# A change to a kernel

A Trainium2 kernel in Tile. Each change is traced through the code before it is run; then its result is given, and at the end why.

## The inputs

From the reference program:

~~~python
D_MODEL = 1024
BATCH = 1
SEQ = 512
DEPTH = 2
DEC_BATCH = 8
DEC_SEQ = 4
PAST_LEN = 4096
PAGE_SIZE = 128
N_A_LAYERS = DEPTH // 2
N_B_LAYERS = DEPTH - N_A_LAYERS
POOL_WINDOWS = (2, 4, 8, 16)
N_POOL_GROUPS = len(POOL_WINDOWS)
POOL_WIDTH = D_MODEL
POOL_GROUP = POOL_WIDTH // N_POOL_GROUPS
POOL_BUF = max(POOL_WINDOWS) - 1
MLA_HEADS = 8
QK_NOPE = 128
QK_ROPE = 64
V_HEAD = 128
KV_RANK = 256
Q_RANK = 384
MLA_WIDTH = MLA_HEADS * V_HEAD
MLA_SCALE = (QK_NOPE + QK_ROPE) ** -0.5
ROPE_THETA = 10000.0
Q_BLOCK = 128
MEM_TOKENS = 256
MEM_HEADS = 4
MEM_HEAD_DIM = 128
MEM_WIDTH = MEM_HEADS * MEM_HEAD_DIM
MEM_SCALE = MEM_HEAD_DIM ** -0.5
IN_A = 2 * POOL_WIDTH + 2 * MEM_WIDTH
IN_B = Q_RANK + MLA_WIDTH + 2 * MEM_WIDTH
OUT_W = POOL_WIDTH + MEM_WIDTH
EPS = 1e-6
kernel_name = 'yoco_pool_mla_memory_decoder'
~~~

The reference program's inputs, by name, type and shape:

~~~text
x_prompt: float32 [1, 512, 1024]
x_sample: float32 [8, 4, 1024]
state_pool: float32 [1, 8, 15, 1024]
cache_ckv: float32 [320, 128, 256]
cache_krope: float32 [320, 128, 64]
cache_mem_k: float32 [2, 8, 256, 4, 128]
cache_mem_v: float32 [2, 8, 256, 4, 128]
page_table: int32 [8, 32]
mem_prompt: float32 [1, 256, 1024]
g_norm: float32 [2, 1024]
w_in_a: float32 [1, 1024, 3072]
w_pool_grp: float32 [1, 4, 256, 256]
pool_scale: float32 [1, 1024]
w_in_b: float32 [1, 1024, 2432]
g_q_latent: float32 [1, 384]
w_q_up: float32 [1, 384, 1536]
g_kv_in: float32 [1024]
w_kv_down: float32 [1024, 320]
g_kv_latent: float32 [256]
w_k_up: float32 [256, 8, 128]
w_v_up: float32 [256, 8, 128]
g_mem: float32 [2, 1024]
w_mem_k: float32 [2, 1024, 512]
w_mem_v: float32 [2, 1024, 512]
w_out: float32 [2, 1536, 1024]
g_final: float32 [1024]
~~~

## The kernel

This version passes the check below. Parts that the changes do not touch are left out, as marked.

~~~python
from contextlib import ExitStack
import concourse.bass as bass
import concourse.tile as tile
from concourse import mybir
from concourse._compat import with_exitstack
F32 = mybir.dt.float32
F32R = mybir.dt.float32r
U32 = mybir.dt.uint32
I32 = mybir.dt.int32
AF = mybir.ActivationFunctionType
ALU = mybir.AluOpType
AX = mybir.AxisListType
P = 128
D = 1024
KD = 8
SEQ = 512
NB = 8
NT = 4
NS = NB * NT
N = SEQ + NS
HALF = N // 2
EPS = 1e-6
MEM_SCALE = 128 ** -0.5
MLA_SCALE = 192 ** -0.5
PAD = 15
ULEN = PAD + SEQ + NB * (PAD + NT)
SOFF = PAD + SEQ
C_ID, C_MASK, C_JSUM, C_SEL = 0, 128, 256, 384
C_NCOS, C_NSIN, C_IFIX, C_MOD, C_TMASK, C_ALL = 416, 448, 480, 544, 545, 549
@with_exitstack
def trunk_kernel(ctx: ExitStack, tc: tile.TileContext, A, O):
    nc = tc.nc
    PSUM = bass.MemoryType.PSUM
    count = [0]
    def nm(s):
        count[0] += 1
        return f"{s}{count[0]}"
    class Pool:
        def __init__(self, name, side, **tags):
            self.cm = tc.tile_pool(name=nm(name), bufs=1, side=side, reuse_waits="tile")
            self.p = self.cm.__enter__()
            self.tags = tags
        def __call__(self, tag, dt=F32, n=None):
            size, bufs = self.tags[tag]
            t = self.p.tile([P, size], dt, tag=tag, name=nm(tag), bufs=bufs)
            return t if n is None else t[:, :n]
        def close(self):
            self.cm.__exit__(None, None, None)
    class Banks:
        def __init__(self, **tags):
            self.cm = tc.tile_pool(name=nm("ps"), bufs=1, space=PSUM, reuse_waits="tile")
            self.p = self.cm.__enter__()
            self.tags = tags
        def __call__(self, tag):
            return self.p.tile([P, 512], F32, tag=tag, name=nm(tag), bufs=self.tags[tag])
        def close(self):
            self.cm.__exit__(None, None, None)
    def fr(ap):
        return ap.bitcast(F32)
    turn = [0]
    def evac(out, src):
        turn[0] += 1
        if turn[0] % 2:
            nc.scalar.copy(out, src)
        else:
            nc.vector.tensor_copy(out, src)
    def split(h, l, src, eng=None):
        nc.scalar.copy(h, src)
        (eng or nc.vector).tensor_tensor(out=l, in0=src, in1=fr(h), op=ALU.subtract)
        return h, l
    def mm3(out, wh, wl, xh, xl, start, stop):
        nc.tensor.matmul(out, lhsT=wh, rhs=xh, start=start, stop=False)
        nc.tensor.matmul(out, lhsT=wh, rhs=xl, start=False, stop=False)
        nc.tensor.matmul(out, lhsT=wl, rhs=xh, start=False, stop=stop)
    const_cm = tc.tile_pool(name="const", bufs=1, side="left")
    const = const_cm.__enter__()
    small = Pool("small", "left", s=(16, 24))
    pr = Pool("pr", "left", r=(N, 1))
    pt = Pool("pt", "left", t=(N, 4))
    pw = Pool("pw", "left", wr=(D, 3), wh=(D, 2), wl=(D, 2))
    ph = Pool("ph", "left", h=(N, 16))
    px = Pool("px", "left", x=(N, 8))
    ps_ = Banks(pa=4, tr=3, ac=1)
    def cst(shape, dt=F32):
        return const.tile(shape, dt, name=nm("c"))
    def st(n):
        return small("s", n=n)
    cp = cst([P, C_ALL])
    nc.gpsimd.dma_start(cp, A["c_pack"])
    ident = cp[:, C_ID : C_ID + P]
    cmask = cp[:, C_MASK : C_MASK + P]
    jsum = cp[:, C_JSUM : C_JSUM + P]
    sel = cp[:, C_SEL : C_SEL + NS]
    ncos = cp[:, C_NCOS : C_NCOS + 32]
    nsin = cp[:, C_NSIN : C_NSIN + 32]
    ifix = cp[:, C_IFIX : C_IFIX + 64].rearrange("p (g c) -> p g c", g=4)
    ones = cst([P, 1])
    nc.gpsimd.memset(ones, 1.0)
    mhalf = cst([P, 16])
    nc.gpsimd.memset(mhalf, -0.5)
    def transpose(out, in_, k=P):
        nc.tensor.transpose(out, in_, ident[:k, :k])
    G_N, G_KV, G_M, G_PS, G_CKV, G_Q, NG = 0, 16, 24, 40, 48, 50, 53
    gT = cst([P, NG])
    nc.sync.dma_start(gT, A["gains"])
    xT = [px("x") for _ in range(KD)]
    first = [pw("wr") for _ in range(2)]
    for k in range(KD):
        nc.sync.dma_start(xT[k], A["x_T"][k])
        if k < 2:
            nc.sync.dma_start(first[k].rearrange("p (k c) -> p k c", k=KD), A["w_in_a"][20 + k])
    def gain(base, k):
        return gT[:, base + k : base + k + 1]
    def rstd_cols(ssq, n, rows, width, r=None):
        v = st(n)
        nc.vector.tensor_scalar(
            out=v[:rows], in0=ssq[:rows], scalar1=1.0 / width, scalar2=EPS, op0=ALU.mult, op1=ALU.add
        )
        r = st(n) if r is None else r
        nc.gpsimd.tensor_tensor(out=r[:rows], in0=v[:rows], in1=mhalf[:rows, :n], op=ALU.pow)
        return r
    def spread(r, bc):
        ps = ps_("tr")
        for j in range(4):
            transpose(ps[:, j * P : (j + 1) * P], r[:, j : j + 1].broadcast_to([P, P]))
        nc.vector.tensor_copy(bc[:, :SEQ], ps)
        ps = ps_("tr")
        transpose(ps[:, :NS], r[:NS, 4:5].broadcast_to([NS, P]), NS)
        nc.vector.tensor_copy(bc[:, SEQ:], ps[:, :NS])
        return bc
    def rstd_from_T(tiles, width, bc):
        acc = pt("t")
        for i, t in enumerate(tiles):
            if i == 0:
# ... lines 135 to 139 left out
        ps = ps_("tr")
# ... lines 141 to 147 left out
        return spread(rstd_cols(s, 5, P, width), bc)
    def normed(base, also={}, do=None):
        out = []
        for k in range(KD):
            if k in also:
                do(*also[k])
            h, l = ph("h", F32R), ph("h", F32R)
            nc.scalar.activation(h, xT[k], AF.Copy, scale=gain(base, k))
            nc.vector.scalar_tensor_tensor(
                out=l, in0=xT[k], scalar=gain(base, k), in1=fr(h), op0=ALU.mult, op1=ALU.subtract
            )
            out.append((h, l))
        return out
    def load_w(src, k, c):
        t = pw("wr")
        v = t[:, : k * c].rearrange("p (k c) -> p k c", k=k)
        nc.sync.dma_start(v, src)
        return t, v
    def split_w(t, k, c, eng=None):
        n = k * c
        h, l = split(pw("wh", F32R, n), pw("wl", F32R, n), t[:, :n], eng)
        return h.rearrange("p (k c) -> p k c", k=k), l.rearrange("p (k c) -> p k c", k=k)
    def products(ps, half, wh, wl, c, xs, ks):
        o = half * HALF
        n = len(ks)
        for i, k in enumerate(ks):
            h, l = xs[k]
            mm3(
                ps, wh[:, i, c], wl[:, i, c], h[:, o : o + HALF], l[:, o : o + HALF], i == 0, i == n - 1
            )
    def proj(wh, wl, c0, cn, xs, ks, done):
        for half in range(2):
            ps = ps_("pa")
            products(ps[:cn, :HALF], half, wh, wl, slice(c0, c0 + cn), xs, ks)
            done(half, ps)
    def unit(w, xs, f, z, part):
        t, v = load_w(w[f], KD, P)
        wh, wl = split_w(t, KD, P, nc.gpsimd)
        proj(wh, wl, 0, P, xs, range(KD), lambda half, ps: part(z, half, ps))
        return z
    def scaled(out, half, ps, bc, scale=None, rows=P):
        o = half * HALF
        if scale is None:
            nc.vector.tensor_tensor(
                out=out[:rows, o : o + HALF], in0=ps[:rows, :HALF], in1=bc[:rows, o : o + HALF], op=ALU.mult
            )
        else:
            nc.vector.scalar_tensor_tensor(
                out=out[:rows, o : o + HALF],
                in0=ps[:rows, :HALF],
                scalar=scale,
                in1=bc[:rows, o : o + HALF],
                op0=ALU.mult,
                op1=ALU.mult,
            )
    def gate_part(z, half, ps):
        o = half * HALF
        scaled(z, half, ps, rstd, 0.5)
        th = pt("t")
        nc.scalar.activation(th[:, :HALF], z[:, o : o + HALF], AF.Tanh)
        nc.vector.scalar_tensor_tensor(
            out=z[:, o : o + HALF],
            in0=th[:, :HALF],
            scalar=1.0,
            in1=z[:, o : o + HALF],
            op0=ALU.add,
            op1=ALU.mult,
        )
    def gate_unit(w, xs, f, z):
        return unit(w, xs, f, z, gate_part)
    memr = cst([P, 2])
    def mem_project(l, kvp):
        mp = Pool("mp", "right", x=(2048, 1), mh=(256, 3), ml=(256, 3), k=(D, 2))
        x = mp("x")
        nc.sync.dma_start(x, A["mem_T"])
        xv = x.rearrange("p (k t) -> p k t", k=KD)
        if l == 0:
            acc = pt("t", n=512)
            nc.scalar.activation(acc, x[:, :512], AF.Square)
            for i in range(1, 4):
                tmp = pt("t", n=512)
                nc.scalar.activation(tmp, x[:, i * 512 : (i + 1) * 512], AF.Square)
                nc.vector.tensor_tensor(out=acc, in0=acc, in1=tmp, op=ALU.add)
            nc.vector.tensor_tensor(out=acc[:, :256], in0=acc[:, :256], in1=acc[:, 256:], op=ALU.add)
            ps = ps_("tr")
            for m in range(2):
                nc.tensor.matmul(ps[:, m : m + 1], lhsT=acc[:, m * P : (m + 1) * P], rhs=ones, start=True, stop=True)
            s = st(2)
            nc.vector.tensor_copy(s, ps[:, :2])
            rstd_cols(s, 2, P, D, memr)
        pts = {(w, m): ps_("pa") for w in "kv" for m in range(2)}
        for s in range(4):
            hl = []
# ... lines 241 to 287 left out
        return res
    def mem_scores(ma, h, qh, ql, kv):
        kh, kl = kv[:2]
        es = []
# ... lines 292 to 306 left out
        return es
    def mem_values(ma, h, es, kv, gate):
        vh, vl = kv[2:]
        po = ps_("pa")
        for m in range(2):
            ps = ps_("tr")
            for i in range(4):
                transpose(ps[:, i * P : (i + 1) * P], es[i // 2][:, i % 2, m * P : (m + 1) * P])
            th, tl = ma("p", F32R), ma("p", F32R)
            split(th, tl, ps)
            c = slice(h * P, (h + 1) * P)
            mm3(po, vh[:, m, c], vl[:, m, c], th, tl, m == 0, m == 1)
        nc.vector.tensor_tensor(out=gate[:, :SEQ], in0=po, in1=gate[:, :SEQ], op=ALU.mult)
    def spread_view(z):
        return z.rearrange("p (h b c) -> p h b c", h=4, c=36)[:, :, :, :NT]
    def mem_sample(l, zp, qz, gates, between):
        ss = ps_("ac")
        for b in range(NB):
            t = zp("cs")
            nc.sync.dma_start(t, A["mem_kT"][l, b].rearrange("p h m -> p (h m)"))
            for h in range(4):
                nc.tensor.matmul(
                    ss[h * NS : (h + 1) * NS, :256],
                    lhsT=qz[:, h * 288 + b * NS : h * 288 + (b + 1) * NS],
                    rhs=t[:, h * 256 : (h + 1) * 256],
                    start=b == 0,
                    stop=b == NB - 1,
                )
        nx, sm, rs = st(1), st(1), st(1)
        nc.vector.tensor_reduce(out=nx, in_=ss[:, :256], axis=AX.X, op=ALU.max, negate=True)
        e = zp("e")
        nc.scalar.activation(e[:, :256], ss[:, :256], AF.Exp, bias=nx, accum_out=sm)
        nc.vector.reciprocal(out=rs, in_=sm)
        nc.vector.tensor_scalar_mul(e[:, :256], e[:, :256], rs)
        ps = ps_("tr")
        for m in range(2):
            transpose(ps[:, m * P : (m + 1) * P], e[:, m * P : (m + 1) * P])
        ptz = []
        for m in range(2):
            z = zp("z")
            nc.gpsimd.memset(z, 0.0)
            nc.vector.tensor_copy(
                spread_view(z), ps[:, m * P : (m + 1) * P].rearrange("p (h b t) -> p h b t", h=4, b=NB)
            )
            ptz.append(z)
        between()
        os_ = ps_("ac")
        for b in range(NB):
            t = zp("cs")
            vv = t.rearrange("p (m f) -> p m f", m=2)
            nc.sync.dma_start(vv, A["cache_mem_v"][l, b].rearrange("(m p) h c -> p m (h c)", p=P))
            for m in range(2):
                for h in range(4):
                    nc.tensor.matmul(
                        os_[h * NS : (h + 1) * NS, :P],
                        lhsT=ptz[m][:, h * 288 + b * NS : h * 288 + (b + 1) * NS],
                        rhs=vv[:, m, h * P : (h + 1) * P],
                        start=b == 0 and m == 0,
                        stop=b == NB - 1 and m == 1,
                    )
        o = zp("e")
        nc.vector.tensor_copy(o[:, :P], os_[:, :P])
        ps = ps_("tr")
        transpose(ps[:, :P], o[:, :P])
        for h in range(4):
            nc.vector.tensor_tensor(
                out=gates[h][:, SEQ:], in0=ps[:, h * NS : (h + 1) * NS], in1=gates[h][:, SEQ:], op=ALU.mult
            )
    def mem_branch(w, xs, f0, l, gates, between):
        kvp = Pool("kvp", "right", kh=(D, 1), kl=(D, 1), vh=(D, 1), vl=(D, 1))
        kv = mem_project(l, kvp)
        zp = Pool("zp", "right", z=(1152, 3), e=(512, 3), p=(512, 4), q=(512, 4), cs=(D, 4))
        qz = zp("z")
        nc.gpsimd.memset(qz, 0.0)
        def q_unit(i):
            def part(q, half, ps):
                o = half * HALF
                n = HALF if half == 0 else SEQ - HALF
                nc.vector.scalar_tensor_tensor(
                    out=q[:, o : o + n],
                    in0=ps[:, :n],
                    scalar=MEM_SCALE,
                    in1=rstd[:, o : o + n],
                    op0=ALU.mult,
                    op1=ALU.mult,
                )
                if half:
                    nc.vector.scalar_tensor_tensor(
                        out=spread_view(qz)[:, i],
                        in0=ps[:, n:HALF].rearrange("p (b t) -> p b t", b=NB),
                        scalar=MEM_SCALE,
                        in1=rstd[:, SEQ:].rearrange("p (b t) -> p b t", b=NB),
                        op0=ALU.mult,
                        op1=ALU.mult,
                    )
            q = unit(w, xs, f0 + i, zp("q"), part)
            return split(zp("q", F32R), zp("q", F32R), q)
        q = q_unit(0)
        between(0)
        for i in range(4):
            es = mem_scores(zp, i, *q, kv)
            if i < 3:
                q = q_unit(i + 1)
                mem_values(zp, i, es, kv, gates[i])
                between(i + 1)
        def rest():
            mem_values(zp, 3, es, kv, gates[3])
            between(4)
        mem_sample(l, zp, qz, gates, rest)
        zp.close()
        kvp.close()
    wa = A["w_in_a"]
    pg = Pool("pg", "right", g=(N, 13))
    gm, gt = [], [None] * 8
    w0 = Pool("w0", "right", h=(D, 2), l=(D, 2))
    fw = [(w0("h", F32R), w0("l", F32R)) for _ in range(2)]
    def first_w(i, part):
        c = slice(part * 512, part * 512 + 512)
        split(fw[i][0][:, c], fw[i][1][:, c], first[i][:, c])
    hx = normed(G_N, {0: (0, 0), 1: (1, 0), 3: (0, 1), 4: (1, 1)}, first_w)
    fps = [(ps_("pa"), ps_("pa")) for _ in range(2)]
    for k in range(KD):
        for i in range(2):
            wh, wl = (t.rearrange("p (k c) -> p k c", k=KD) for t in fw[i])
            for half in range(2):
                o = half * HALF
                h, l = hx[k]
                mm3(
                    fps[i][half][:, :HALF],
# ... lines 436 to 441 left out
                )
    t, v = load_w(wa[22], KD, P)
    wh, wl = split_w(t, KD, P)
    fps.append((ps_("tr"), ps_("ac")))
    for half in range(2):
        products(fps[2][half][:, :HALF], half, wh, wl, slice(0, P), hx, range(KD))
    w0.close()
    rstd = rstd_from_T(xT, D, pr("r"))
    for i in range(3):
        gm.append(pg("g"))
        for half in range(2):
            gate_part(gm[i], half, fps[i][half])
    def gate_a(f):
        gt[f] = gate_unit(wa, hx, 8 + f, pg("g"))
    for i in range(3, 4):
        gm.append(gate_unit(wa, hx, 20 + i, pg("g")))
    mem_branch(wa, hx, 16, 0, gm, lambda i: gate_a((6, 7, 4, 5, 2)[i]))
    up = Pool(
        "up", "right", sp=(KD * NB * PAD, 1), us=(PAD + NB * PAD, 2), wg=(512, 2), wh=(512, 2), wl=(512, 2),
        u=(ULEN, 3), v=(ULEN, 3), x=(N, 6),
    )
    sp = up("sp")
    nc.sync.dma_start(sp, A["state_T"])
    def pool_unit(g, i, xs):
        w = 2 << g
        def part(u, half, ps):
            if half == 0:
                nc.gpsimd.memset(u[:, :PAD], 0.0)
                nc.vector.tensor_tensor(out=u[:, PAD : PAD + HALF], in0=ps[:, :HALF], in1=rstd[:, :HALF], op=ALU.mult)
                return
            n = SEQ - HALF
            nc.vector.tensor_tensor(out=u[:, PAD + HALF : SOFF], in0=ps[:, :n], in1=rstd[:, HALF:SEQ], op=ALU.mult)
            nc.vector.tensor_tensor(
                out=u[:, SOFF:].rearrange("p (b s) -> p b s", b=NB)[:, :, PAD:],
                in0=ps[:, n:HALF].rearrange("p (b t) -> p b t", b=NB),
                in1=rstd[:, SEQ:].rearrange("p (b t) -> p b t", b=NB),
                op=ALU.mult,
            )
        f = 2 * g + i
        u = unit(wa, hx, f, up("u"), part)
        su = u[:, SOFF:].rearrange("p (b s) -> p b s", b=NB)
        c = slice(f * NB * PAD, (f + 1) * NB * PAD)
        nc.gpsimd.tensor_copy(su[:, :, :PAD], sp[:, c].rearrange("p (b s) -> p b s", b=NB))
        us = up("us")
        nc.scalar.copy(us[:, :PAD], u[:, SEQ : SEQ + PAD])
        nc.scalar.copy(us[:, PAD:].rearrange("p (b s) -> p b s", b=NB), su[:, :, NT:])
        nc.gpsimd.dma_start(O["pool_T"][f], us)
        cur = u
        for e in range(g + 1):
            d = 1 << e
            nx = up("v")
            lo = 2 * d - 1
            nc.vector.tensor_tensor(out=nx[:, lo:], in0=cur[:, lo:], in1=cur[:, lo - d : ULEN - d], op=ALU.add)
            cur = nx
        nc.vector.tensor_tensor(out=cur[:, PAD : PAD + 16], in0=cur[:, PAD : PAD + 16], in1=ifix[:, g, :], op=ALU.mult)
        p = pt("t")
        nc.vector.scalar_tensor_tensor(
            out=p[:, :SEQ], in0=cur[:, PAD:SOFF], scalar=1.0 / w, in1=u[:, PAD:SOFF], op0=ALU.mult, op1=ALU.subtract
        )
        nc.vector.scalar_tensor_tensor(
            out=p[:, SEQ:].rearrange("p (b t) -> p b t", b=NB),
            in0=cur[:, SOFF:].rearrange("p (b s) -> p b s", b=NB)[:, :, PAD:],
            scalar=1.0 / w,
            in1=su[:, :, PAD:],
            op0=ALU.mult,
            op1=ALU.subtract,
        )
        xs.append(split(up("x", F32R), up("x", F32R), p))
    def pool_mixed(g, xs):
        tg = up("wg")
        nc.sync.dma_start(
            tg.rearrange("p (k d) -> p k d", k=2), A["w_pool_grp"][0, g].rearrange("(k p) d -> p k d", p=P)
        )
        wgh, wgl = split(up("wh", F32R), up("wl", F32R), tg)
        wgh = wgh.rearrange("p (k d) -> p k d", k=2)
        wgl = wgl.rearrange("p (k d) -> p k d", k=2)
        for i in range(2):
            f = 2 * g + i
            def done(half, ps):
                o = half * HALF
                nc.vector.scalar_tensor_tensor(
                    out=gt[f][:, o : o + HALF],
                    in0=ps[:, :HALF],
                    scalar=gain(G_PS, f),
                    in1=gt[f][:, o : o + HALF],
                    op0=ALU.mult,
                    op1=ALU.mult,
                )
            proj(wgh, wgl, i * P, P, xs, range(2), done)
    pooled = {g: [] for g in range(4)}
    for g, f in ((3, 3), (2, 0), (1, 1), (0, None)):
        pool_unit(g, 0, pooled[g])
        pool_unit(g, 1, pooled[g])
        if f is not None:
            gate_a(f)
        pool_mixed(g, pooled[g])
    up.close()
    gh = Pool("gh", "right", h=(N, 12))
    order = [8, 9, 10, 11, 6, 7, 4, 5, 2, 3, 0, 1]
    mixed = {}
    for k in order:
        mixed[k] = split(gh("h", F32R), pg("g", F32R), gm[k - 8] if k >= 8 else gt[k])
    wo = A["w_out_a"]
    for f in range(KD):
        pts = [ps_("pa"), ps_("pa")]
        for s in range(2):
            t = pw("wr")
            nc.sync.dma_start(t[:, :768], wo[f, s].rearrange("p k c -> p (k c)"))
            wh, wl = split_w(t, 6, P, nc.gpsimd)
            for half in range(2):
                o = half * HALF
# ... lines 553 to 580 left out
        wh, wl = split_w(t, KD, c)
        out = ck[f] if f < 2 else kr0
        proj(wh, wl, 0, c, hk, range(KD), lambda half, ps: scaled(out, half, ps, rstd, rows=c))
    hx = normed(G_N + KD)
    dram = ctx.enter_context(tc.tile_pool(name="dram", bufs=1, space=bass.MemoryType.DRAM))
    x1d = dram.tile([4, P, D], F32, name="x1d")
# ... lines 587 to 596 left out
    ps = ps_("tr")
# ... lines 598 to 614 left out
    def rope_T(x, rows, n, tab, tmp):
        cosT, sinT = tab
        sw, y = tmp(), tmp()
        for r in range(0, rows, 64):
            nc.scalar.copy(sw[r : r + 32, :n], x[r + 32 : r + 64, :n])
            nc.vector.tensor_copy(sw[r + 32 : r + 64, :n], x[r : r + 32, :n])
        nc.vector.tensor_tensor(out=sw[:rows, :n], in0=sw[:rows, :n], in1=sinT[:rows, :n], op=ALU.mult)
        nc.vector.tensor_tensor(out=y[:rows, :n], in0=x[:rows, :n], in1=cosT[:rows, :n], op=ALU.mult)
        nc.vector.tensor_tensor(out=y[:rows, :n], in0=y[:rows, :n], in1=sw[:rows, :n], op=ALU.add)
        return y
# ... lines 625 to 628 left out
    kr = rope_T(kr0, 64, N, tab, lambda: rp("y"))
# ... lines 630 to 633 left out
    ps = ps_("tr")
# ... lines 635 to 638 left out
    krT_s = cst([64, NS])
# ... lines 640 to 644 left out
    for r in (0, 64):
        nc.scalar.copy(kkh[r : r + 64, :SEQ], kr[:64, :SEQ])
    for r in (0, 64):
        nc.vector.tensor_tensor(out=kkl[r : r + 64, :SEQ], in0=kr[:64, :SEQ], in1=fr(kkh)[:64, :SEQ], op=ALU.subtract)
    rp.close()
    wb = A["w_in_b"]
    cq = []
    for f in range(3):
        cq.append(unit(wb, hx, f, cr("c"), lambda z, half, ps: scaled(z, half, ps, rstd)))
    rq = rstd_from_T(cq, 384, pc("r"))
    cqs = cst([P, 3, NS])
    cqx = []
    for k in range(3):
        nc.vector.tensor_scalar_mul(cq[k], cq[k], gain(G_Q, k))
        nc.vector.tensor_copy(cqs[:, k, :], cq[k][:, SEQ:])
        cqx.append(split(pc("c", F32R), pc("c", F32R), cq[k][:, :SEQ]))
    cr.close()
    pg = Pool("pg", "right", g=(N, 9))
    pm = Pool("pm", "right", g=(N, 4))
    QT = cst([P, 2, NB, NS])
    Qr = [cst([P, NB, NS]) for i in range(2)]
    for i in range(2):
        nc.gpsimd.memset(Qr[i], 0.0)
    def sample_q():
        sq = Pool("sq", "left", a=(512, 4), w=(2048, 1), wq=(1536, 2))
        ps = ps_("ac")
        for k in range(3):
            t = sq("wq")
            nc.sync.dma_start(t.rearrange("p (f c) -> p f c", f=12), A["w_q"][:, :, k, :])
            for j in range(4):
                nc.tensor.matmul(
                    ps[j * NS : (j + 1) * NS, :384],
                    lhsT=cqs[:, k, :],
# ... lines 678 to 682 left out
        nc.vector.tensor_copy(
            rq4[:, :P].rearrange("p (j t) -> p j t", j=4), rq[:, SEQ:].unsqueeze(1).broadcast_to([P, 4, NS])
        )
        pc_ = ps_("tr")
# ... lines 687 to 696 left out
        rv = r[:, :128].rearrange("p (h c) -> p h c", h=2)
        cb = ncos.unsqueeze(1).broadcast_to([P, 2, 32])
        sb = nsin.unsqueeze(1).broadcast_to([P, 2, 32])
        nc.vector.tensor_tensor(out=t1, in0=x1, in1=cb, op=ALU.mult)
        nc.vector.tensor_tensor(out=t2, in0=x2, in1=sb, op=ALU.mult)
        nc.vector.tensor_tensor(out=rv[:, :, :32], in0=t1, in1=t2, op=ALU.subtract)
        nc.vector.tensor_tensor(out=t1, in0=x1, in1=sb, op=ALU.mult)
        nc.vector.tensor_tensor(out=t2, in0=x2, in1=cb, op=ALU.mult)
        nc.vector.tensor_tensor(out=rv[:, :, 32:], in0=t1, in1=t2, op=ALU.add)
        ps = ps_("tr")
        for hh in range(2):
            transpose(ps[:, hh * P : (hh + 1) * P], q[:, hh * P : (hh + 1) * P])
        transpose(ps[:, 256:384], r[:, :P])
        qn = sq("a")
        nc.vector.tensor_copy(qn[:, :256], ps[:, :256])
        for par in range(2):
            dst = Qr[par][64 * par : 64 * par + 64].rearrange("p b (j h t) -> p j b h t", j=4, h=2)
            for hh in range(2):
                nc.vector.tensor_copy(
                    dst[:, :, :, hh, :],
                    ps[64 * hh : 64 * hh + 64, 256:384].rearrange("p (j b t) -> p j b t", j=4, b=NB),
                )
        v = []
        for k in range(2):
            t = pw("wr")
            nc.sync.dma_start(t, A["w_k_up"][k * P : (k + 1) * P].rearrange("p h c -> p (h c)"))
            v.append(t)
        wv = sq("w").rearrange("p (h c) -> p h c", h=8)
        for h0 in range(0, 8, 2):
            ps = ps_("tr")
            pv = ps.rearrange("p (h c) -> p h c", h=2)
            for hh in range(2):
                for k in range(2):
                    transpose(pv[:, hh, k * P : (k + 1) * P], v[k][:, (h0 + hh) * P : (h0 + hh + 1) * P])
            evac(wv[:, h0 : h0 + 2, :], pv)
        ps = ps_("ac")
        for hh in range(2):
            for j in range(4):
# ... lines 735 to 743 left out
        ps = ps_("tr")
        for i in range(4):
            transpose(ps[:, i * P : (i + 1) * P], ql[:, i * P : (i + 1) * P])
        for hh in range(2):
            for k in range(2):
                c = (hh * 2 + k) * P
                nc.vector.tensor_copy(
                    QT[:, k].rearrange("p b (j h t) -> p j b h t", j=4, h=2)[:, :, :, hh, :],
                    ps[:, c : c + P].rearrange("p (j b t) -> p j b t", j=4, b=NB),
                )
        sq.close()
    sample_q()
    gt = [None] * 8
    def gate_b(f):
        gt[f] = gate_unit(wb, hx, 3 + f, pg("g"))
    gm = [gate_unit(wb, hx, 15 + i, pm("g")) for i in range(4)]
    mem_branch(wb, hx, 11, 1, gm, gate_b)
    gs = cst([P, 12, NS])
    gmd = dram.tile([4, P, SEQ], F32, name="gmd")
    for h in range(4):
        nc.gpsimd.tensor_copy(gs[:, 8 + h, :], gm[h][:, SEQ:])
        nc.gpsimd.dma_start(gmd[h], gm[h][:, :SEQ])
    pm.close()
    ps_.close()
    ps_ = Banks(pa=2, tr=4, ac=2)
    pro = Pool("pro", "right", kr=(512, 4), kt=(512, 5), rt=(512, 3), os=(2048, 1), c=(96, 3))
    nats = Pool("nats", "right", nat=(2048, 4))
    pt_i = cst([P, 32], I32)
    nc.sync.dma_start(pt_i, A["page_rows"].unsqueeze(1).broadcast_to([8, 16, 32]))
    idx = cst([P, 32], U32)
    nc.vector.tensor_scalar(
        out=idx, in0=pt_i, scalar1=16.0, scalar2=cp[:, C_MOD : C_MOD + 1], op0=ALU.mult, op1=ALU.add
    )
    ckv_rows = A["cache_ckv"].rearrange("n (r s) c -> (n r) (s c)", s=8)
    kr_rows = A["cache_krope"].rearrange("n (r s) c -> (n r) (s c)", s=8)
    stats_m = cst([P, NB])
    stats_s = cst([P, NB])
    ostore = pro("os").rearrange("p (b c) -> p b c", b=NB)
    part_of = {}
    def round_scores(b, r):
        nat, krt = [], []
        for hr in range(2):
            col = b * 4 + r * 2 + hr
            off = bass.IndirectOffsetOnAxis(ap=idx[:, col : col + 1], axis=0)
            t, tr = nats("nat"), pro("kr")
            nc.gpsimd.indirect_dma_start(out=t, out_offset=None, in_=ckv_rows, in_offset=off)
            nc.gpsimd.indirect_dma_start(out=tr, out_offset=None, in_=kr_rows, in_offset=off)
            nat.append(t.rearrange("p (s c) -> p s c", s=8))
            krt.append(tr)
        ss = ps_("ac")
        for ih in range(2):
            kt = {}
            for k in range(2):
                for hr in range(2):
                    ps = ps_("tr")
                    for par in range(2):
                        for i in range(2):
                            c = (par * 2 + i) * P
                            transpose(ps[:, c : c + P], nat[hr][:, 4 * ih + 2 * i + par, k * P : (k + 1) * P])
                    x = pro("kt")
                    evac(x, ps)
                    kt[hr, k] = x
            ps = ps_("tr")
            for hr in range(2):
                for i in range(2):
                    c = (hr * 2 + i) * P
                    transpose(ps[:, c : c + P], krt[hr][:, (2 * ih + i) * P : (2 * ih + i + 1) * P])
            xr = pro("kt")
            evac(xr, ps)
            o = ss[:, ih * 256 : (ih + 1) * 256]
            for k in range(3):
                for j in range(4):
                    hr, par = j // 2, j % 2
                    if k < 2:
                        lhsT, rhs = QT[:, k, b, :], kt[hr, k][:, par * 256 : (par + 1) * 256]
                    else:
                        lhsT, rhs = Qr[par][:, b, :], xr[:, hr * 256 : (hr + 1) * 256]
                    nc.tensor.matmul(o[j * NS : (j + 1) * NS, :], lhsT=lhsT, rhs=rhs, start=k == 0, stop=k == 2)
        nx, sm = st(1), st(1)
        nc.vector.tensor_reduce(out=nx, in_=ss, axis=AX.X, op=ALU.max, negate=True)
        e = pro("rt")
        nc.scalar.activation(e, ss, AF.Exp, bias=nx, accum_out=sm)
        return b, r, nat, e, nx, sm
    def round_values(b, r, nat, e, nx, sm):
        ps = ps_("tr")
        for i in range(4):
            transpose(ps[:, i * P : (i + 1) * P], e[:, i * P : (i + 1) * P])
        pT = pro("rt")
        evac(pT, ps)
        po = ps_("ac")
        for i in range(4):
            for j in range(4):
                hr, par = j // 2, j % 2
                nc.tensor.matmul(
                    po[j * NS : (j + 1) * NS, :256],
                    lhsT=pT[:, i * P + j * NS : i * P + (j + 1) * NS],
                    rhs=nat[hr][:, 2 * i + par, :],
                    start=i == 0,
                    stop=i == 3,
# ... lines 843 to 863 left out
    def step():
        if going:
            round_values(*going.pop())
        if rounds:
            going.append(round_scores(*rounds.pop(0)))
# ... lines 869 to 880 left out
    def pair_weights(src, j):
        t = pat("wu")
        nc.sync.dma_start(
            t.rearrange("p (k c) -> p k c", k=2),
            src[:, 2 * j : 2 * j + 2, :].rearrange("(k p) h c -> p k (h c)", p=P),
        )
        h, l = split(pat("wuh", F32R), pat("wul", F32R), t)
        return h.rearrange("p (k c) -> p k c", k=2), l.rearrange("p (k c) -> p k c", k=2)
    def values(j):
        wh, wl = pair_weights(A["w_v_up"], j)
# ... lines 891 to 901 left out
    def q_proj(f, out):
        t = pat("qw")
        nc.sync.dma_start(t, A["w_q"][:, f].rearrange("p k c -> p (k c)"))
        qh, ql = split(pat("qh", F32R), pat("ql", F32R), t)
        ps = ps_("pa")
        for k in range(3):
            c = slice(k * P, (k + 1) * P)
            mm3(ps, qh[:, c], ql[:, c], cqx[k][0], cqx[k][1], k == 0, k == 2)
        nc.vector.scalar_tensor_tensor(
            out=out, in0=ps, scalar=MLA_SCALE, in1=rq[:, :SEQ], op0=ALU.mult, op1=ALU.mult
        )
        return out
# ... lines 914 to 926 left out
    def head_inputs(h, wk):
        hh = h % 2
        c2 = slice(hh * P, (hh + 1) * P)
        q = q_proj(3 * (h // 2) + hh, pat("q"))
        qh, ql = split(pat("q", F32R), pat("q", F32R), q)
        ps = ps_("pa")
        for k in range(2):
            mm3(ps, wk[0][:, k, c2], wk[1][:, k, c2], ckx[k][0], ckx[k][1], k == 0, k == 1)
        kh, kl = split(pat("kx", F32R), pat("kx", F32R), ps)
        return qh, ql, kh, kl
    def head_scores(qr, qh, ql, kh, kl):
        es = []
# ... lines 939 to 953 left out
        return es
    def head_values(h, es, vx, gate):
        c2 = slice(h % 2 * P, (h % 2 + 1) * P)
        po = ps_("pa")
        for j in range(4):
            n = (4 - j) * P
            ps = ps_("tr")
            for i in range(j, 4):
                transpose(ps[:, (i - j) * P : (i - j + 1) * P], es[i][:, j * P : (j + 1) * P])
            th, tl = pat("p", F32R), pat("p", F32R)
            split(th[:, :n], tl[:, :n], ps[:, :n])
            mm3(po[:, j * P :], vx[0][:, j, c2], vx[1][:, j, c2], th[:, :n], tl[:, :n], j == 0, j == 3)
        nc.vector.tensor_tensor(out=gate[:, :SEQ], in0=po, in1=gate[:, :SEQ], op=ALU.mult)
    def combine():
        ps = ps_("tr")
        sv = ps[:NS, :NS].rearrange("p (b t) -> p b t", b=NB)
        for b in range(NB):
            for k in range(2):
                nc.tensor.matmul(
                    sv[:, b, :], lhsT=QT[:, k, b, :], rhs=ckT_s[:, k, b * NT : (b + 1) * NT], start=k == 0, stop=False
                )
            nc.tensor.matmul(
                sv[:, b, :], lhsT=Qr[0][:64, b, :], rhs=krT_s[:, b * NT : (b + 1) * NT], start=False, stop=True
            )
        w = pro("c")
        tail = w[:NS, :NS].rearrange("p (b t) -> p b t", b=NB)
        nc.vector.tensor_tensor(
            out=tail,
            in0=sv,
            in1=cp[:NS, C_TMASK : C_TMASK + NT].unsqueeze(1).broadcast_to([NS, NB, NT]),
            op=ALU.add,
        )
        tst = w[:NS, 64:80]
        nc.vector.tensor_reduce(out=tst[:, :NB], in_=tail, axis=AX.X, op=ALU.max, negate=True)
        nc.vector.tensor_tensor(out=tail, in0=tail, in1=tst[:, :NB].unsqueeze(2).broadcast_to([NS, NB, NT]), op=ALU.add)
        nc.scalar.activation(w[:NS, :NS], w[:NS, :NS], AF.Exp)
        nc.vector.tensor_reduce(out=tst[:, NB:], in_=tail, axis=AX.X, op=ALU.add)
        L = P + NS
        ps = ps_("tr")
# ... lines 993 to 995 left out
        transpose(ps[:NB, L + P : 2 * L], tst[:, NB:], NS)
        ms = pro("kt")
        nc.vector.tensor_copy(ms[:NB, : 2 * L], ps[:NB, : 2 * L])
        m, s = ms[:NB, :L], ms[:NB, L : 2 * L]
# ... lines 1000 to 1009 left out
        ps = ps_("tr")
# ... lines 1011 to 1030 left out
        ps = ps_("tr")
# ... lines 1032 to 1051 left out
        on = pro("kt")
        nc.vector.tensor_copy(on, po)
        ps = ps_("tr")
# ... lines 1055 to 1086 left out
        ps = ps_("tr")
# ... lines 1088 to 1108 left out
        es = head_scores(qr[h % 2], *x)
# ... lines 1110 to 1142 left out
    def prepare(fh, s):
        wp = fin if fh and s >= 2 else fw
        ks = order[s]
        t = wp("wr")
        v = t.rearrange("p (k c) -> p k c", k=2)
        nc.sync.dma_start(
            v, wo[ks[0] * P : (ks[0] + 2) * P, fh * 512 : (fh + 1) * 512].rearrange("(k p) c -> p k c", p=P)
        )
        wh, wl = split(wp("wh", F32R), wp("wl", F32R), t, nc.gpsimd)
        return v, wh.rearrange("p (k c) -> p k c", k=2), wl.rearrange("p (k c) -> p k c", k=2)
    prepared = [prepare(*slabs.pop(0))]
    for fh in range(2):
# ... lines 1155 to 1157 left out
        def run(j):
            c = slice(j * P, (j + 1) * P)
            for s, wh, wl in ready:
                for i, k in enumerate(order[s]):
                    h, l = mixed[k]
                    mm3(pts[j], h[:, c], l[:, c], wh[:, i, :], wl[:, i, :], s == 0 and i == 0, s == 5 and i == 1)
# ... lines 1164 to 1198 left out
        for j in range(4):
            xf = x1n[j][:, f]
            nc.vector.tensor_tensor(out=xf, in0=pts[j], in1=xf, op=ALU.add)
            nc.scalar.activation(fin("j"), xf, AF.Square, accum_out=ssq[:, 2 * j + fh : 2 * j + fh + 1])
            nc.vector.tensor_tensor(out=xf, in0=xf, in1=gfin[:, f], op=ALU.mult)
            if fh:
                sq = st(1)
                nc.vector.tensor_tensor(
                    out=sq, in0=ssq[:, 2 * j : 2 * j + 1], in1=ssq[:, 2 * j + 1 : 2 * j + 2], op=ALU.add
                )
                r = rstd_cols(sq, 1, P, D)
                nc.scalar.activation(x1n[j][:, :512], x1n[j][:, :512], AF.Copy, scale=r)
                nc.sync.dma_start(O["y_p"][0, j * P : (j + 1) * P, :512], x1n[j][:, :512])
                nc.vector.tensor_scalar_mul(xf, xf, r)
                nc.sync.dma_start(O["y_p"][0, j * P : (j + 1) * P, 512:], xf)
    for p in (fw, pro, pg, pc, fin, pt, pr, small):
        p.close()
    const_cm.__exit__(None, None, None)
    ps_.close()
_INS = [
    "cache_ckv", "cache_krope", "cache_mem_v", "w_pool_grp", "w_kv_down", "w_k_up", "w_v_up",
    "w_mem_k", "w_mem_v", "g_final",
]
_OUTS = [
    ("y_p", (1, 512, 1024)),
    ("y_s", (8, 4, 1024)),
    ("pool_T", (KD, P, PAD + NB * PAD)),
    ("ckv_T", (2, P, N)),
    ("kr_T", (64, N)),
    ("mem_k", (2, 1, 256, 4, 128)),
    ("mem_v", (2, 1, 256, 4, 128)),
]
def _layouts(a):
    import numpy as np
    c = np.ascontiguousarray
    x = np.concatenate([a["x_prompt"][0], a["x_sample"].reshape(NS, D)], axis=0)
    gains = [a["g_norm"].reshape(-1), a["g_kv_in"], a["g_mem"].reshape(-1), a["pool_scale"][0], a["g_kv_latent"]]
    gains = np.concatenate(gains + [a["g_q_latent"][0]])
    order = [8, 9, 10, 11, 6, 7, 4, 5, 2, 3, 0, 1]
    wo = a["w_out"][0].reshape(12, P, KD, P)[order].reshape(2, 6, P, KD, P)
    wq = a["w_q_up"][0].reshape(3, P, 4, 2, 192)
    nope = wq[..., :128].transpose(2, 3, 1, 0, 4)
    rope = wq[..., 128:].transpose(2, 1, 0, 3, 4).reshape(4, 1, P, 3, P)
    return {
        "x_T": c(x.T.reshape(KD, P, N)),
        "gains": c(gains.reshape(-1, P).T),
        "mem_T": c(a["mem_prompt"][0].T.reshape(KD, P, 256).transpose(1, 0, 2).reshape(P, KD * 256)),
        "state_T": c(
            a["state_pool"][0].reshape(NB * PAD, KD, P).transpose(2, 1, 0).reshape(P, KD * NB * PAD)
        ),
        "mem_kT": c(a["cache_mem_k"].transpose(0, 1, 4, 3, 2)),
        "w_in_a": c(a["w_in_a"][0].reshape(KD, P, -1, P).transpose(2, 1, 0, 3)),
        "w_in_b": c(a["w_in_b"][0].reshape(KD, P, -1, P).transpose(2, 1, 0, 3)),
        "w_out_a": c(wo.transpose(3, 0, 2, 1, 4)),
        "w_out_b": c(a["w_out"][1]),
        "w_q": c(np.concatenate([nope, rope], axis=1).reshape(12, P, 3, P).transpose(1, 0, 2, 3)),
        "page_rows": c(a["page_table"].reshape(NB, 4, 8).transpose(2, 0, 1).reshape(8, 32)),
    }
def _constants():
    import numpy as np
    f32 = np.float32
    pack = np.zeros((P, C_ALL), f32)
    p = np.arange(P)
    pack[:, C_ID : C_ID + P] = np.eye(P, dtype=f32)
    pack[:, C_MASK : C_MASK + P] = np.where(p[None, :] <= p[:, None], 0.0, -1e30)
    pack[:, C_JSUM : C_JSUM + P] = p[None, :] % NS == p[:, None] % NS
    pack[:, C_SEL : C_SEL + NS] = np.arange(NS)[None, :] == p[:, None] % NS
    inv = (10000.0 ** (-np.arange(32) / 32)).astype(f32)
    pos = np.concatenate([np.arange(SEQ), 4096 + np.arange(NS) % NT]).astype(f32)
    ang = inv[:, None] * pos[None, :]
    cos, sin = np.cos(ang), np.sin(ang)
    c_cos = np.concatenate([cos] * 4, axis=0).astype(f32)
    c_sin = np.concatenate([-sin, sin] * 2, axis=0).astype(f32)
    nat = SEQ + p % NS
    pack[:, C_NCOS : C_NCOS + 32] = cos[:, nat].T
    pack[:, C_NSIN : C_NSIN + 32] = sin[:, nat].T
    for g in range(4):
        w = 2 << g
        pack[:, C_IFIX + 16 * g : C_IFIX + 16 * (g + 1)] = w / np.minimum(np.arange(16) + 1, w)
    pack[:, C_MOD] = p % 16
    t = np.arange(NS) % NT
    pack[:NS, C_TMASK : C_TMASK + NT] = np.where(np.arange(NT)[None, :] <= t[:, None], 0.0, -1e30)
    return {
        "c_pack": pack,
        "c_cos": np.ascontiguousarray(c_cos),
        "c_sin": np.ascontiguousarray(c_sin),
    }
def kernel(**inputs):
    import numpy as np
    import concourse.bacc as bacc
    from concourse.bass_utils import run_bass_kernel_spmd
    nc = bacc.Bacc("TRN2", target_bir_lowering=False, num_devices=1)
    a = {n: np.asarray(v) for n, v in inputs.items()}
    arrays = {n: np.ascontiguousarray(a[n]) for n in _INS}
# ... lines 1293 to 1295 left out
    for n, a in arrays.items():
        feeds[f"in_{n}"] = a
        ins[n] = nc.dram_tensor(f"in_{n}", a.shape, mybir.dt.from_np(a.dtype), kind="ExternalInput").ap()
    for n, shape in _OUTS:
        outs[n] = nc.dram_tensor(f"out_{n}", shape, F32, kind="ExternalOutput").ap()
# ... lines 1301 to 1304 left out
    pool, ckv, kr = got["pool_T"], got["ckv_T"].reshape(256, N), got["kr_T"]
    ps = pool[:, :, PAD:].reshape(KD, P, NB, PAD).transpose(2, 3, 0, 1).reshape(1, NB, PAD, D)
# ... lines 1307 to 1320 left out
~~~

## The check

Each version is built for the chip and then run in the instruction-level simulator with its race detector on. The run must end, and the outputs must be finite and agree with the reference within bounds. A version can fail by a data race, a semaphore race, a deadlock, NaN or inf, wrong values, a read of memory that it has not written, or a refusal by the build. The simulator fills memory that was never written with NaN and refuses most reads of bytes that still belong to an earlier tile. Tile gives a tile its slot at its first write; tiles of one tag take their slots in the order in which the code first writes them, while other ready work may be reordered; a deadlock over slots is found when the kernel is built.

## Change 1, to the kernel above

~~~diff
--- before.py
+++ after.py
@@ -26,7 +26,7 @@
 ULEN = PAD + SEQ + NB * (PAD + NT)
 SOFF = PAD + SEQ
 C_ID, C_MASK, C_JSUM, C_SEL = 0, 128, 256, 384
-C_NCOS, C_NSIN, C_IFIX, C_MOD, C_TMASK, C_ALL = 416, 448, 480, 544, 545, 549
+C_NCOS, C_NSIN, C_IFIX, C_MOD, C_TMASK, C_ALL = 416, 448, 480, 544, 546, 550
 @with_exitstack
 def trunk_kernel(ctx: ExitStack, tc: tile.TileContext, A, O):
     nc = tc.nc
@@ -86,7 +86,6 @@
     def st(n):
         return small("s", n=n)
     cp = cst([P, C_ALL])
-    nc.gpsimd.dma_start(cp, A["c_pack"])
     ident = cp[:, C_ID : C_ID + P]
     cmask = cp[:, C_MASK : C_MASK + P]
     jsum = cp[:, C_JSUM : C_JSUM + P]
@@ -109,6 +108,7 @@
         nc.sync.dma_start(xT[k], A["x_T"][k])
         if k < 2:
             nc.sync.dma_start(first[k].rearrange("p (k c) -> p k c", k=KD), A["w_in_a"][20 + k])
+    nc.sync.dma_start(cp, A["c_pack"])
     def gain(base, k):
         return gT[:, base + k : base + k + 1]
     def rstd_cols(ssq, n, rows, width, r=None):
@@ -180,9 +180,9 @@
             ps = ps_("pa")
             products(ps[:cn, :HALF], half, wh, wl, slice(c0, c0 + cn), xs, ks)
             done(half, ps)
-    def unit(w, xs, f, z, part):
+    def unit(w, xs, f, z, part, eng=None):
         t, v = load_w(w[f], KD, P)
-        wh, wl = split_w(t, KD, P, nc.gpsimd)
+        wh, wl = split_w(t, KD, P, eng or nc.gpsimd)
         proj(wh, wl, 0, P, xs, range(KD), lambda half, ps: part(z, half, ps))
         return z
     def scaled(out, half, ps, bc, scale=None, rows=P):
@@ -213,8 +213,8 @@
             op0=ALU.add,
             op1=ALU.mult,
         )
-    def gate_unit(w, xs, f, z):
-        return unit(w, xs, f, z, gate_part)
+    def gate_unit(w, xs, f, z, eng=None):
+        return unit(w, xs, f, z, gate_part, eng)
     memr = cst([P, 2])
     def mem_project(l, kvp):
         mp = Pool("mp", "right", x=(2048, 1), mh=(256, 3), ml=(256, 3), k=(D, 2))
@@ -338,6 +338,7 @@
         nc.scalar.activation(e[:, :256], ss[:, :256], AF.Exp, bias=nx, accum_out=sm)
         nc.vector.reciprocal(out=rs, in_=sm)
         nc.vector.tensor_scalar_mul(e[:, :256], e[:, :256], rs)
+        between[0]()
         ps = ps_("tr")
         for m in range(2):
             transpose(ps[:, m * P : (m + 1) * P], e[:, m * P : (m + 1) * P])
@@ -349,7 +350,7 @@
                 spread_view(z), ps[:, m * P : (m + 1) * P].rearrange("p (h b t) -> p h b t", h=4, b=NB)
             )
             ptz.append(z)
-        between()
+        between[1]()
         os_ = ps_("ac")
         for b in range(NB):
             t = zp("cs")
@@ -409,10 +410,9 @@
                 q = q_unit(i + 1)
                 mem_values(zp, i, es, kv, gates[i])
                 between(i + 1)
-        def rest():
-            mem_values(zp, 3, es, kv, gates[3])
-            between(4)
-        mem_sample(l, zp, qz, gates, rest)
+        mem_sample(
+            l, zp, qz, gates, (lambda: mem_values(zp, 3, es, kv, gates[3]), lambda: between(4))
+        )
         zp.close()
         kvp.close()
     wa = A["w_in_a"]
@@ -454,11 +454,11 @@
     def gate_a(f):
         gt[f] = gate_unit(wa, hx, 8 + f, pg("g"))
     for i in range(3, 4):
-        gm.append(gate_unit(wa, hx, 20 + i, pg("g")))
+        gm.append(gate_unit(wa, hx, 20 + i, pg("g"), nc.vector))
     mem_branch(wa, hx, 16, 0, gm, lambda i: gate_a((6, 7, 4, 5, 2)[i]))
     up = Pool(
         "up", "right", sp=(KD * NB * PAD, 1), us=(PAD + NB * PAD, 2), wg=(512, 2), wh=(512, 2), wl=(512, 2),
-        u=(ULEN, 3), v=(ULEN, 3), x=(N, 6),
+        u=(ULEN, 3), v=(ULEN, 3), x=(N, 8),
     )
     sp = up("sp")
     nc.sync.dma_start(sp, A["state_T"])
@@ -529,12 +529,13 @@
                 )
             proj(wgh, wgl, i * P, P, xs, range(2), done)
     pooled = {g: [] for g in range(4)}
-    for g, f in ((3, 3), (2, 0), (1, 1), (0, None)):
+    for g, f in ((3, None), (2, 3), (1, 0), (0, 1)):
         pool_unit(g, 0, pooled[g])
         pool_unit(g, 1, pooled[g])
         if f is not None:
+            pool_mixed(g + 1, pooled[g + 1])
             gate_a(f)
-        pool_mixed(g, pooled[g])
+    pool_mixed(0, pooled[0])
     up.close()
     gh = Pool("gh", "right", h=(N, 12))
     order = [8, 9, 10, 11, 6, 7, 4, 5, 2, 3, 0, 1]
@@ -662,9 +663,7 @@
     pg = Pool("pg", "right", g=(N, 9))
     pm = Pool("pm", "right", g=(N, 4))
     QT = cst([P, 2, NB, NS])
-    Qr = [cst([P, NB, NS]) for i in range(2)]
-    for i in range(2):
-        nc.gpsimd.memset(Qr[i], 0.0)
+    Qr = cst([P, NB, NS])
     def sample_q():
         sq = Pool("sq", "left", a=(512, 4), w=(2048, 1), wq=(1536, 2))
         ps = ps_("ac")
@@ -710,7 +709,7 @@
         qn = sq("a")
         nc.vector.tensor_copy(qn[:, :256], ps[:, :256])
         for par in range(2):
-            dst = Qr[par][64 * par : 64 * par + 64].rearrange("p b (j h t) -> p j b h t", j=4, h=2)
+            dst = Qr[64 * par : 64 * par + 64].rearrange("p b (j h t) -> p j b h t", j=4, h=2)
             for hh in range(2):
                 nc.vector.tensor_copy(
                     dst[:, :, :, hh, :],
@@ -765,17 +764,23 @@
         nc.gpsimd.dma_start(gmd[h], gm[h][:, :SEQ])
     pm.close()
     ps_.close()
-    ps_ = Banks(pa=2, tr=4, ac=2)
+    ps_ = Banks(pa=1, tr=5, ac=2)
     pro = Pool("pro", "right", kr=(512, 4), kt=(512, 5), rt=(512, 3), os=(2048, 1), c=(96, 3))
     nats = Pool("nats", "right", nat=(2048, 4))
-    pt_i = cst([P, 32], I32)
-    nc.sync.dma_start(pt_i, A["page_rows"].unsqueeze(1).broadcast_to([8, 16, 32]))
-    idx = cst([P, 32], U32)
-    nc.vector.tensor_scalar(
-        out=idx, in0=pt_i, scalar1=16.0, scalar2=cp[:, C_MOD : C_MOD + 1], op0=ALU.mult, op1=ALU.add
-    )
+    idx = cst([P, 160], U32)
+    with_pages = pt("t", I32)[:, :160]
+    nc.sync.dma_start(with_pages[:, :32], A["page_rows"].unsqueeze(1).broadcast_to([8, 16, 32]))
+    nc.sync.dma_start(with_pages[:, 32:], A["page_pairs"].unsqueeze(1).broadcast_to([2, 64, 128]))
+    for c, size, n in ((slice(0, 32), 16.0, 0), (slice(32, 160), 64.0, 1)):
+        nc.vector.tensor_scalar(
+            out=idx[:, c],
+            in0=with_pages[:, c],
+            scalar1=size,
+            scalar2=cp[:, C_MOD + n : C_MOD + n + 1],
+            op0=ALU.mult,
+            op1=ALU.add,
+        )
     ckv_rows = A["cache_ckv"].rearrange("n (r s) c -> (n r) (s c)", s=8)
-    kr_rows = A["cache_krope"].rearrange("n (r s) c -> (n r) (s c)", s=8)
     stats_m = cst([P, NB])
     stats_s = cst([P, NB])
     ostore = pro("os").rearrange("p (b c) -> p b c", b=NB)
@@ -784,12 +789,17 @@
         nat, krt = [], []
         for hr in range(2):
             col = b * 4 + r * 2 + hr
+            t, tr = nats("nat"), pro("kr")
             off = bass.IndirectOffsetOnAxis(ap=idx[:, col : col + 1], axis=0)
-            t, tr = nats("nat"), pro("kr")
             nc.gpsimd.indirect_dma_start(out=t, out_offset=None, in_=ckv_rows, in_offset=off)
-            nc.gpsimd.indirect_dma_start(out=tr, out_offset=None, in_=kr_rows, in_offset=off)
+            for i in range(4):
+                c = 32 + col * 4 + i
+                off = bass.IndirectOffsetOnAxis(ap=idx[:, c : c + 1], axis=0)
+                nc.gpsimd.indirect_dma_start(
+                    out=tr[:, i * P : (i + 1) * P], out_offset=None, in_=A["krope_T"], in_offset=off
+                )
             nat.append(t.rearrange("p (s c) -> p s c", s=8))
-            krt.append(tr)
+            krt.append(tr.rearrange("p (g q i r) -> p g q i r", g=4, q=4, i=2))
         ss = ps_("ac")
         for ih in range(2):
             kt = {}
@@ -803,22 +813,25 @@
                     x = pro("kt")
                     evac(x, ps)
                     kt[hr, k] = x
-            ps = ps_("tr")
-            for hr in range(2):
-                for i in range(2):
-                    c = (hr * 2 + i) * P
-                    transpose(ps[:, c : c + P], krt[hr][:, (2 * ih + i) * P : (2 * ih + i + 1) * P])
-            xr = pro("kt")
-            evac(xr, ps)
             o = ss[:, ih * 256 : (ih + 1) * 256]
-            for k in range(3):
+            for k in range(2):
                 for j in range(4):
-                    hr, par = j // 2, j % 2
-                    if k < 2:
-                        lhsT, rhs = QT[:, k, b, :], kt[hr, k][:, par * 256 : (par + 1) * 256]
-                    else:
-                        lhsT, rhs = Qr[par][:, b, :], xr[:, hr * 256 : (hr + 1) * 256]
-                    nc.tensor.matmul(o[j * NS : (j + 1) * NS, :], lhsT=lhsT, rhs=rhs, start=k == 0, stop=k == 2)
+                    nc.tensor.matmul(
+                        o[j * NS : (j + 1) * NS, :],
+                        lhsT=QT[:, k, b, :],
+                        rhs=kt[j // 2, k][:, j % 2 * 256 : (j % 2 + 1) * 256],
+                        start=k == 0,
+                        stop=False,
+                    )
+            for f in range(2):
+                for j in range(4):
+                    nc.tensor.matmul(
+                        o[j * NS : (j + 1) * NS, :].rearrange("p (i g f r) -> p f g i r", i=2, g=4, f=2)[:, f],
+                        lhsT=Qr[64 * f : 64 * f + 64, b, :],
+                        rhs=krt[j // 2][64 * f : 64 * f + 64, :, 2 * ih + j % 2],
+                        start=False,
+                        stop=f == 1,
+                    )
         nx, sm = st(1), st(1)
         nc.vector.tensor_reduce(out=nx, in_=ss, axis=AX.X, op=ALU.max, negate=True)
         e = pro("rt")
@@ -973,7 +986,7 @@
                     sv[:, b, :], lhsT=QT[:, k, b, :], rhs=ckT_s[:, k, b * NT : (b + 1) * NT], start=k == 0, stop=False
                 )
             nc.tensor.matmul(
-                sv[:, b, :], lhsT=Qr[0][:64, b, :], rhs=krT_s[:, b * NT : (b + 1) * NT], start=False, stop=True
+                sv[:, b, :], lhsT=Qr[:64, b, :], rhs=krT_s[:, b * NT : (b + 1) * NT], start=False, stop=True
             )
         w = pro("c")
         tail = w[:NS, :NS].rearrange("p (b t) -> p b t", b=NB)
@@ -1216,7 +1229,7 @@
     const_cm.__exit__(None, None, None)
     ps_.close()
 _INS = [
-    "cache_ckv", "cache_krope", "cache_mem_v", "w_pool_grp", "w_kv_down", "w_k_up", "w_v_up",
+    "cache_ckv", "cache_mem_v", "w_pool_grp", "w_kv_down", "w_k_up", "w_v_up",
     "w_mem_k", "w_mem_v", "g_final",
 ]
 _OUTS = [
@@ -1252,6 +1265,10 @@
         "w_out_a": c(wo.transpose(3, 0, 2, 1, 4)),
         "w_out_b": c(a["w_out"][1]),
         "w_q": c(np.concatenate([nope, rope], axis=1).reshape(12, P, 3, P).transpose(1, 0, 2, 3)),
+        "krope_T": c(
+            a["cache_krope"].reshape(-1, 16, 2, 2, 2, 64).transpose(0, 5, 2, 4, 3, 1).reshape(-1, P)
+        ),
+        "page_pairs": c(a["page_table"].reshape(NB, 4, 4, 2).transpose(3, 0, 1, 2).reshape(2, 128)),
         "page_rows": c(a["page_table"].reshape(NB, 4, 8).transpose(2, 0, 1).reshape(8, 32)),
     }
 def _constants():
@@ -1276,6 +1293,7 @@
         w = 2 << g
         pack[:, C_IFIX + 16 * g : C_IFIX + 16 * (g + 1)] = w / np.minimum(np.arange(16) + 1, w)
     pack[:, C_MOD] = p % 16
+    pack[:, C_MOD + 1] = p % 64
     t = np.arange(NS) % NT
     pack[:NS, C_TMASK : C_TMASK + NT] = np.where(np.arange(NT)[None, :] <= t[:, None], 0.0, -1e30)
     return {
~~~

### Trace

1. Hunks in order.
- Constants: `C_TMASK` 546, `C_ALL` 550; column 545 of `cp` is new.
- `cp` load moves from the GpSimd queue to Sync, after the `xT` loads.
- `unit`, `gate_unit`: optional engine for the subtract in `split_w`; gate 23 uses VectorE.
- `mem_sample`: `mem_values(3)` runs before the `tr` transposes of `e`, `between(4)` after `ptz`.
- Pool `up`: tag `x` 6 to 8 slots; `pool_mixed` delayed one group; `gate_a` order 3, 0, 1.
- `Qr`: one tile, memsets removed, written in two partition halves.
- Second `Banks`: pa=1, tr=5, ac=2.
- `idx` [128,160]; `with_pages` from `pt("t")`; `page_pairs`.
- `round_scores`: four gathers into `tr` from `krope_T`; rope transposes removed; new rope matmuls on partitions 0-63 and 64-127 into `ss`.
- `combine`: `Qr[:64]`.
- Host: `cache_krope` dropped, `krope_T`, `page_pairs`, `p % 64` added.

2. Is `cp` written before its first read? The views are only slices; the first printed reader, `transpose` through `ident`, is traced after the new `dma_start`. `pack[:, C_MOD + 1]` is column 545 and the mask takes 546:550 = `C_ALL`. No overlap.

3. `mem_sample` slots. `between[0]()` runs while `e` holds one slot of tag `e` (3 slots). In the passing code `e` was written at the same point, with head 3's `es` not yet consumed, so the live count is no higher; `mem_values` now frees `es` earlier. Its two `tr` tiles are read by `split` before the next `ps_("tr")`. `mem_scores` is left out. The printed lines show no cycle.

4. Pool order. g=3 makes 4 `x` tiles, g=2 makes 4 more: 8 live, 8 slots. `pool_mixed(3)` needs `gt[6]`, `gt[7]`, from `mem_branch` (6, 7, 4, 5, 2), then `gate_a(3)`. g=1 reuses the slots of group 3; `pool_mixed(2)` needs `gt[4]`, `gt[5]`; `gate_a(0)`. g=0: `pool_mixed(1)` needs `gt[2]`, `gt[3]`, both made; `gate_a(1)`; `pool_mixed(0)` finds `gt[0]`, `gt[1]`. Each reuse waits on a reader traced earlier. Growth is 2 × 2176 = 4352 bytes; the total cannot be formed.

5. `Qr` coverage. par=0 writes partitions 0-63, par=1 writes 64-127; `(j h t)` = 4·2·4 = 32 columns for each of 8 `b`, both `hh`. Every byte is written, both halves with the same values from `ps[64*hh:64*hh+64, 256:384]`. The memsets leave no gap. `Qr[:64]` in `combine` equals the former `Qr[0][:64]`.

6. pa=1: banks 1+5+2 = 8. In `q_proj` and `head_inputs` each `ps` is read by VectorE or `split` before the next `pa` tile; `po` in `head_values` needs only `tr` tiles while open. `values`, `head_scores` and the allocation of the final `pts` are left out, and are not judged.

7. Indices. `with_pages[:, 32:]` on partition p holds `page_pairs[p // 64]`; column `(b*4+a)*4+g` holds page `page_table[b, a*8 + 2g + f]`, f = p // 64. `idx` = page·64 + p % 64, a row of `krope_T`, which has 64 rows of 128 per page. `col*4+i` runs 0 to 127, so `c` ends at 159. In bounds. Both DMAs fill all 160 columns before the `tensor_scalar`.

8. Layout of the rope keys. Token = r·8 + s2·4 + s1·2 + s0; the transpose gives columns (s2, s0, s1, r), so q = 2·s2 + s0, i = s1. `2 * ih + j % 2` picks s2 = ih, s0 = par, matching `nat[hr][:, 4*ih + 2*i + par]`. In `kt` the column is i·128 + p with p = page_in_8·16 + r = g·32 + f·16 + r, which is `(i g f r)`. Both operands are ordered (g, i, r), 128 columns. The values agree.

9. Accumulation bits. In ih=1 `start=k == 0` clears the bits of the bank in quadrant j after ih=0 has finished there; data in columns 0:256 stays. The k=0 matmul sets all 256 columns of `o`, and the rope matmuls with `start=False` add on subsets. `stop` on f=1 alone changes nothing. No overwrite.

10. Neighbours on TensorE of the rope matmuls. Per ih the stream into the single bank `ss` is: 8 matmuls with K=128; then f=0, j=0..3 with `lhsT=Qr[0:64, b, :]`, `rhs=krt[..][0:64, ...]`; then f=1, j=0..3 with `Qr[64:128]`, `krt[..][64:128]`. The Trainium skill, "TensorE: Matmul & The Clock Gate", states that the row position of a tile follows the start partition of the operands, and that matmuls in distinct row groups run concurrently in the array, starting about 4 ns apart. So f=0 sits at row 0 and f=1 at row 64, with column tile 32j.

11. Do the two row tiles meet in one bank and quadrant? f=0, j=0 writes `ss` partitions 0-31, columns with f=0; f=1, j=0 writes partitions 0-31 of the same bank, the interleaved columns with f=1. They are four instructions apart, each 128 columns long, so program order of start and end does not keep them from overlapping. The Trainium skill, "PSUM — Partial Sum Buffer", says different row tiles cannot access one bank at the same time, that software must synchronise them, and that two such writes into one bank and quadrant raised the collision error when measured; disjoint columns do not help. The passing code avoided this through zero-padded `Qr[par]` with K=128.

12. What orders f=1 after f=0? Tile gives two TensorE instructions queue order only; here both row tiles write `ss`. The inputs of f=1 are the same `Qr` and `krt` tiles that f=0 already waited for, so f=1 adds no semaphore wait of its own. No printed line closes it. The pair occurs at b=0, r=0, ih=0 and in every round.

13. Remaining places. The removed block takes one `tr` and one `kt` tile per ih, lowering slot pressure. `kr` has 4 slots for 2 tiles a round, read in the same round. The gathers run on GpSimd into SBUF, which is legal. `kernel` is left out where the arrays are fed.

14. Weighing. Index arithmetic, `Qr` coverage, pool order and accumulation bits all close. The effect of pa=1 on left-out lines is not determined. The printed lines show one fault present in every round: TensorE writes from row tiles 0 and 64 into the same bank and quadrant of `ss` with only queue order between them. The forecast is a PSUM bank conflict, reported as a data race in the first `round_scores`.

Verdict before the run: it fails with a data race (chance of passing: 17 in 100).

### Result

The version failed with a data race.

~~~text
PsumBankConflict: PSUM bank conflict (core 0): PE WRITE(ac996_5716) and the earlier PE WRITE(ac996_5716) both use PSUM bank 0, partitions 0-31, and nothing orders them: the earlier instruction is PE instruction #3547 and engine PE is only synchronized with PE instructions through #3537. PSUM collision: two Tensor Engine matmuls from different row tiles (stationary operands at SBUF partitions 0 and 64, tiling mode 64x32) write the same PSUM bank quadrant (partitions 0-31 and 0-31) without ordering. The PE array runs different row tiles of one tiling mode concurrently; on trn2 this is NRT error 1004 (PSUM_COLLISION) at 4 or more fp32 columns per matmul and silently wrong sums at 1-2 columns.
Prior Instruction I-5753 :  PE Matmult wait:S[DMASW1_49]>=64 out=[dt.float32@ac996_5716_set:[[512, 32], [32, 4], [128, 2], [1, 16]]] in=[dt.float32@kr993_5683_set:[[512, 64], [128, 4], [1, 32]], dt.float32@c704_4094_set:[[256, 64], [1, 32]]] start_tensor_calc=False stop_tensor_calc=False tile_size=(64, 32) tile_position=(0, 0) 
Current Instruction I-5757 :  PE Matmult out=[dt.float32@ac996_5716_set+16:[[512, 32], [32, 4], [128, 2], [1, 16]]] in=[dt.float32@kr993_5683_set+32768:[[512, 64], [128, 4], [1, 32]], dt.float32@c704_4094_set+16384:[[256, 64], [1, 32]]] start_tensor_calc=False stop_tensor_calc=True tile_size=(64, 32) tile_position=(64, 0) 
~~~

## Trying a fix

Steps 10 to 12 found this fault: I-5753 is the f=0, j=0 rope matmul at `tile_position=(0, 0)`, I-5757 its f=1 partner at (64, 0), four later, both in quadrant 0-31 of `ss`. Zero-padded 128-row `Qr[f]` removes the row tiles and keeps the direct `krope_T` keys.

~~~diff
--- before.py
+++ after.py
@@ -664,5 +664,7 @@
     pm = Pool("pm", "right", g=(N, 4))
     QT = cst([P, 2, NB, NS])
-    Qr = cst([P, NB, NS])
+    Qr = [cst([P, NB, NS]) for i in range(2)]
+    for i in range(2):
+        nc.gpsimd.memset(Qr[i], 0.0)
     def sample_q():
         sq = Pool("sq", "left", a=(512, 4), w=(2048, 1), wq=(1536, 2))
@@ -710,5 +712,5 @@
         nc.vector.tensor_copy(qn[:, :256], ps[:, :256])
         for par in range(2):
-            dst = Qr[64 * par : 64 * par + 64].rearrange("p b (j h t) -> p j b h t", j=4, h=2)
+            dst = Qr[par][64 * par : 64 * par + 64].rearrange("p b (j h t) -> p j b h t", j=4, h=2)
             for hh in range(2):
                 nc.vector.tensor_copy(
@@ -828,6 +830,6 @@
                     nc.tensor.matmul(
                         o[j * NS : (j + 1) * NS, :].rearrange("p (i g f r) -> p f g i r", i=2, g=4, f=2)[:, f],
-                        lhsT=Qr[64 * f : 64 * f + 64, b, :],
-                        rhs=krt[j // 2][64 * f : 64 * f + 64, :, 2 * ih + j % 2],
+                        lhsT=Qr[f][:, b, :],
+                        rhs=krt[j // 2][:, :, 2 * ih + j % 2],
                         start=False,
                         stop=f == 1,
@@ -987,5 +989,5 @@
                 )
             nc.tensor.matmul(
-                sv[:, b, :], lhsT=Qr[:64, b, :], rhs=krT_s[:, b * NT : (b + 1) * NT], start=False, stop=True
+                sv[:, b, :], lhsT=Qr[0][:64, b, :], rhs=krT_s[:, b * NT : (b + 1) * NT], start=False, stop=True
             )
         w = pro("c")
~~~

Every matmul into `ss` now spans 128 rows, so queue order suffices, between the two `ih` passes as well. The unwanted half of `krt` meets zeros, leaving the f=0 and f=1 scores unchanged. The second `Qr` tile adds 1024 bytes per partition to the failing version, and `idx` remains larger than in the passing one; the SBUF total cannot be formed. That and a fault hidden after the first round are the main risks. Chance of passing: 83 in 100.

The patched version passed the check.

The pass confirms that the outputs agree with the reference with both `Qr[f]` operands spanning 128 partitions, and that the second tile fits; the patched version was not run on a chip. The patch cures the fault. It gives up the single `Qr` tile and brings the memsets back, but keeps `krope_T` and still does without the rope transposes. In `combine`, `Qr[0][:64, b, :]` starts at partition 0 only, so nothing there needs mending.

## Why change 1 failed

The deciding rule comes from the Trainium skill, "PSUM — Partial Sum Buffer": different row tiles must not write one bank and quadrant at once, and software has to order them. Before the change the zero-padded `Qr[par]`, contracted over all 128 partitions, protected these lines. A chip would be harmed by the failing version: each rope matmul writes 4·2·16 = 128 columns, and the skill page reports error 1004 at 4 or more fp32 columns.

The trace in hindsight. Steps 10 to 12 decided it, and they hold.

Steps 3 and 6 rested on left-out lines (`mem_scores`; `values`, `head_scores`, the final `pts`), and step 4 left the space total open. The patch changes only `Qr`, its uses and the partition slice of `krt` in the rope matmuls, so the pass of the patched version settles pa=1, the 8 slots of `x` and the reordering in `mem_sample` for this check. It also bears out the indices and layout of steps 7 and 8 in the simulator. The message does not name the round, so "first `round_scores`" stays likely.

To carry over. When a change makes matmuls read partition slices, for instance in place of a zero-padded 128-partition operand, compare the start partitions of the operands of neighbouring matmuls: different row tiles that write the same PSUM bank and quadrant can collide, even on disjoint columns, when only queue order on TensorE stands between them.
